# A change to a kernel

A Trainium2 kernel in Tile. Each change is traced through the code before it is run; then its result is given, and at the end why.

## The inputs

From the reference program:

~~~python
D_MODEL = 2048
BATCH = 1
SEQ = 256
DEPTH = 2
N_A_LAYERS = max(1, DEPTH // 2)
N_B_LAYERS = DEPTH - N_A_LAYERS
S5_GROUP_CH = 16
S5_GROUPS = D_MODEL // S5_GROUP_CH
S5_STATE = 64
HEAD_DIM = 128
N_HEADS = D_MODEL // HEAD_DIM
N_KV_HEADS = 4
DILATED_PATTERNS = ((128, 1), (512, 4), (2048, 16))
N_GROUPS = len(DILATED_PATTERNS)
FFN_HIDDEN = ((8 * D_MODEL // 3 + 255) // 256) * 256
EPS = 1e-6
NEG_INF = -1e30
kernel_name = "yoco_s5_dilated_attention_hybrid"
_drawn_inputs = setup_inputs
def setup_inputs(seed: int = 0) -> dict:
    key = jax.random.key(seed)
    ks = jax.random.split(key, 24)
    f32 = jnp.float32
    def nrm(k, shape, scale):
        return jax.random.normal(k, shape, f32) * scale
    na, nbl, D, F = N_A_LAYERS, N_B_LAYERS, D_MODEL, FFN_HIDDEN
    G, P, C = S5_GROUPS, S5_STATE, S5_GROUP_CH
    x = nrm(ks[0], (BATCH, SEQ, D), 1.0)
    n_idx = jnp.arange(P, dtype=f32)
    s5_lam_re = -0.5 + nrm(ks[1], (na, G, P), 0.01)
    s5_lam_im = math.pi * n_idx + nrm(ks[2], (na, G, P), 0.01)
    s5_log_dt = jax.random.uniform(ks[3], (na, G), f32, math.log(1e-3), math.log(1e-1))
    s5_b_re = nrm(ks[4], (na, G, P, C), (2 * C) ** -0.5)
    s5_b_im = nrm(ks[5], (na, G, P, C), (2 * C) ** -0.5)
    s5_c_re = nrm(ks[6], (na, G, C, P), (2 * P) ** -0.5)
    s5_c_im = nrm(ks[7], (na, G, C, P), (2 * P) ** -0.5)
    s5_d = nrm(ks[8], (na, D), 1.0)
    s5_w_glu = nrm(ks[9], (na, D, 2 * D), D ** -0.5)
    a_norm_mix = 1.0 + nrm(ks[10], (na, D), 0.02)
    ffn_norm = 1.0 + nrm(ks[11], (DEPTH, D), 0.02)
    ffn_w_in = nrm(ks[12], (DEPTH, D, 2 * F), D ** -0.5)
    ffn_w_out = nrm(ks[13], (DEPTH, F, D), F ** -0.5)
    b_norm_mix = 1.0 + nrm(ks[14], (nbl, D), 0.02)
    attn_w_q = nrm(ks[15], (nbl, D, N_GROUPS * N_HEADS * HEAD_DIM), D ** -0.5)
    attn_w_o = nrm(ks[16], (nbl, N_HEADS * HEAD_DIM, D), (N_HEADS * HEAD_DIM) ** -0.5)
    kv_norm = 1.0 + nrm(ks[17], (D,), 0.02)
    w_kv = nrm(ks[18], (D, 2 * N_KV_HEADS * HEAD_DIM), D ** -0.5)
    final_norm = 1.0 + nrm(ks[19], (D,), 0.02)
    return {"x": x, "s5_lam_re": s5_lam_re, "s5_lam_im": s5_lam_im, "s5_log_dt": s5_log_dt,
            "s5_b_re": s5_b_re, "s5_b_im": s5_b_im, "s5_c_re": s5_c_re, "s5_c_im": s5_c_im,
            "s5_d": s5_d, "s5_w_glu": s5_w_glu, "a_norm_mix": a_norm_mix,
            "ffn_norm": ffn_norm, "ffn_w_in": ffn_w_in, "ffn_w_out": ffn_w_out,
            "b_norm_mix": b_norm_mix, "attn_w_q": attn_w_q, "attn_w_o": attn_w_o,
            "kv_norm": kv_norm, "w_kv": w_kv, "final_norm": final_norm}
def setup_inputs(seed=0):
    import zlib
    import numpy as np
    out = dict(_drawn_inputs(seed))
    spreads = {}
    factors = {'s5_lam_re': 8.0,
     's5_b_re': 3.469,
     's5_b_im': 3.482,
     's5_c_re': 3.502,
     's5_c_im': 3.472,
     'a_norm_mix': 6.004,
     'ffn_norm': 2.867,
     'b_norm_mix': 8.0,
     'kv_norm': 8.0,
     'final_norm': 2.913}
    for name, (base, spread) in spreads.items():
        noise = np.random.default_rng([zlib.crc32(name.encode()), seed]).standard_normal(out[name].shape)
        drawn = base * np.exp(spread * noise) if base else spread * noise
        out[name] = jnp.asarray(drawn.astype(out[name].dtype))
    for name, factor in factors.items():
        out[name] = (out[name] * factor).astype(out[name].dtype)
    return out
~~~

## The kernel

This version passes the check below. Parts that the changes do not touch are left out, as marked.

~~~python
import math
from contextlib import ExitStack
import numpy as np
import concourse.bass as bass
import concourse.tile as tile
from concourse import mybir
F32 = mybir.dt.float32
F32R = mybir.dt.float32r
I32 = mybir.dt.int32
AF = mybir.ActivationFunctionType
ALU = mybir.AluOpType
PSUM = bass.MemoryType.PSUM
D = 2048
T = 256
KT = D // 128
FH = 5632
HD = 128
NH = 16
# ... lines 19 to 27 stand in the diff
    p = np.arange(128)
    c[:, C_ID:C_ID + 128] = np.eye(128, dtype=np.float32)
# ... lines 30 to 39 stand in the diff
        sm = s[:, 128 * m:128 * m + 128]
        ok1 = (t >= sm) & (t % 4 == sm % 4)
        ok2 = (t >= sm) & (t % 16 == sm % 16)
        ok = np.concatenate([ok0, ok1, ok2], axis=1)
        c[:, C_MK + 512 * m:C_MK + 512 * m + 512] = np.where(ok, 0.0, NEG)
    return c
def layouts(i):
    f = lambda v: np.ascontiguousarray(v)
# ... lines 48 to 54 stand in the diff
    o["gcol"] = f(np.concatenate([v.reshape(16, 128).T for v in vs], axis=1))
# ... lines 56 to 66 stand in the diff
    o["glu"] = f(pairs(i["s5_w_glu"][0], 4))
    o["kv"] = f(cols(i["w_kv"], 1))
    q = i["attn_w_q"][0].reshape(8, 2, 128, 12, 512)[:, :, :, [b for p in QPAIRS for b in p]]
    o["wq"] = f(q.reshape(8, 2, 128, 6, 1024).transpose(3, 0, 2, 1, 4).reshape(6, 8, 128, 2048))
    o["wo"] = f(cols(i["attn_w_o"][0], 2))
# ... lines 72 to 74 left out
    o["gf"] = f(i["final_norm"].reshape(1, 2048))
    return o
def bc(ap, shape, axes):
    for a in axes:
        ap = ap.unsqueeze(a)
    return ap.broadcast_to(list(shape))
class Trunk:
    LA = 2
    NRAW = 3
    PLAIN = 8
# ... lines 85 to 91 left out
    def bank(self, i):
        return self.p_ps.tile([128, 512], F32, tag=f"b{i}", name=self.nm("b"))
    def acc(self):
        self.n_acc += 1
        return self.bank(self.n_acc % 6)
    def misc(self):
        self.n_misc += 1
        return self.bank(6 + self.n_misc % 2)
    def scr(self):
        return self.p_scr.tile([128, 1024], F32, tag="scr", name=self.nm("scr"))
    def wtile(self, tag, dt=F32R):
        return self.p_w.tile([128, 1024], dt, tag=tag, name=self.nm(tag))
    def ztile(self, i, dt=F32R):
        return self.p5.tile([128, 4096], dt, tag=f"z{i}", name=self.nm("z"))
# ... lines 106 to 116 left out
    def tr(self, out, in_, n=128):
        self.nc.tensor.transpose(out, in_, self.ident[:n, :n])
    def setup(self):
        ctx, tc = self.ctx, self.tc
        self.p_c = ctx.enter_context(tc.tile_pool(name="const", bufs=1))
        self.p_w = ctx.enter_context(tc.tile_pool(name="w", bufs=3))
        self.p_x = ctx.enter_context(tc.tile_pool(name="x", bufs=1))
        self.p_xt = ctx.enter_context(tc.tile_pool(name="xt", bufs=1))
        self.p_scr = ctx.enter_context(tc.tile_pool(name="scr", bufs=2))
# ... lines 126 to 132 stand in the diff
        self.r_end = self.p_c.tile([128, 2, 4], F32, name="r_end")
        self.rq = self.p_c.tile([128, 2], F32, name="rq")
        self.p_ps = ctx.enter_context(tc.tile_pool(name="ps", bufs=1, space=PSUM))
        self.n_acc, self.n_misc = 1, 0
    def exp_steps(self, out, x, t, n, r, p):
        I = lambda v: v.bitcast(I32)
        ln2h, ln2l = 0.693359375, -2.12194440e-4
        st = []
        st.append(lambda: self.ts(x, x, 87.0, -87.0, ALU.min, ALU.max))
        st.append(lambda: self.ts(t, x, 1.4426950408889634, MAGIC, ALU.mult, ALU.add))
        st.append(lambda: self.ts(n, t, MAGIC, None, ALU.subtract))
        st.append(lambda: self.ts(I(t), I(t), 23, None, ALU.logical_shift_left))
        st.append(lambda: self.stt(r, n, -ln2h, x, ALU.mult, ALU.add))
        st.append(lambda: self.ts(I(t), I(t), 127 << 23, None, ALU.add))
        st.append(lambda: self.stt(r, n, -ln2l, r, ALU.mult, ALU.add))
        cs = [0.00138889, 0.00836914, 0.04166714, 0.16666506, 0.49999998, 1.0]
        st.append(lambda: self.ts(p, r, cs[0], None, ALU.mult))
        for c in cs[1:]:
            st.append(lambda c=c: self.stt(p, p, c, r, ALU.add, ALU.mult))
        st.append(lambda: self.stt(out, p, 1.0, t, ALU.add, ALU.mult))
        return st
    def s5_load(self):
        nc, a = self.nc, self.a
        p5 = self.p5 = self.s5ctx.enter_context(self.tc.tile_pool(name="s5", bufs=1))
        par = self.wtile("hi", F32)
        self.par, self.dgn = par[:, 0:192], par[:, 192:320]
        nc.sync.dma_start(par[:, 0:320], a["par"])
# ... lines 160 to 184 stand in the diff
        def small(w, keep=False):
            i = next(i for i, u in enumerate(used[keep]) if u + w <= 1024)
            used[keep][i] += w
            return pools[keep][i][:, used[keep][i] - w:used[keep][i]]
        self.small = small
    def cmul(self, eng, out, ar, ais, x, xs, t1, t2):
        eng.tensor_tensor(t1, ar, x, ALU.mult)
        eng.tensor_tensor(t2, ais, xs, ALU.mult)
        eng.tensor_tensor(out, t1, t2, ALU.add)
    def s5_homes(self):
        homes = [[self.bank(i), 0] for i in (0, 1, 2, 3)]
        def ps(w):
            h = next(h for h in homes if h[1] + w <= 512)
# ... lines 198 to 200 left out
        self.den, self.li2 = ps(64), self.small(64)
        self.nc.scalar.activation(self.den, self.par[:, 0:64], AF.Square)
        self.nc.scalar.activation(self.li2, self.par[:, 64:128], AF.Square)
    def s5_params(self, rms):
        nc = self.nc
        tt, ts, stt = self.tt, self.ts, self.stt
        mul, add, sub = ALU.mult, ALU.add, ALU.subtract
        I = lambda v: v.bitcast(I32)
        ins, ps, den, l2 = self.small, self.psmall, self.den, self.li2
# ... lines 210 to 213 left out
        kk = ps(64)
# ... lines 215 to 218 left out
        tt(zz, lr, dt, mul)
        e_ops = self.exp_steps(mag, zz, t, n, r, p)
        pio = []
        pio.append(lambda: tt(ang, li, dt, mul))
        pio.append(lambda: ts(k2, ang, 1.0 / math.pi, MAGIC, mul, add))
        pio.append(lambda: tt(den, den, l2, add))
        pio.append(lambda: ts(kk, k2, MAGIC, None, sub))
        pio.append(lambda: ts(I(k2), I(k2), 31, None, ALU.logical_shift_left))
        pio.append(lambda: stt(ang, kk, -3.140625, ang, mul, add))
        pio.append(lambda: stt(ap_[:, 64:128], kk, -9.676535897932e-4, ang, mul, add))
        pio.append(lambda: nc.vector.reciprocal(dens, den))
        pio.append(lambda: ts(I(az[:, 0:64]), I(ap_[:, 64:128]), 1, 1, ALU.logical_shift_left, ALU.logical_shift_right))
        pio.append(lambda: nc.vector.tensor_copy(app[:, 64:128], ap_[:, 64:128]))
        pio.append(lambda: ts(app[:, 0:64], az[:, 0:64], -1.0, math.pi / 2, mul, add))
        pio.append(lambda: ts(ap_[:, 0:64], az[:, 0:64], -1.0, math.pi / 2, mul, add))
        pio.append(lambda: tt(az, app, ap_, mul))
        cs = [2.60184171e-06, -1.98073914e-04, 8.33302476e-03, -1.66666567e-01]
        pio.append(lambda: ts(pp, az, cs[0], None, mul))
        for c in cs[1:]:
            pio.append(lambda c=c: stt(pp, pp, c, az, add, mul))
        pio.append(lambda: stt(pp, pp, 1.0, ap_, add, mul))
# ... lines 240 to 244 left out
        lam = self.lam = self.small(768, True).rearrange("p (k r q) -> p k r q", k=4, r=3)
# ... lines 246 to 251 left out
        def by(o, c, x, n):
            sh = [128, n, 2, 64]
            self.cmul(nc.vector, o, bc(c[:, 0], sh, [1, 1]), bc(c[:, 1], sh, [1, 1]), x[:, :, 1:3], x[:, :, 0:2], kv(t1, n), kv(t2, n))
        tt(lam[:, 0, 1:3], bc(mags, S3, [1]), pp.rearrange("p (r q) -> p r q", r=2), mul)
        ts(lam[:, 0, 0], lam[:, 0, 2], -1.0, None, mul)
        nc.vector.tensor_copy(low[:, 0], lam[:, 0, 1:3])
        ts(nr[:, 0], lam[:, 0, 1], -1.0, None, add)
        ts(nr[:, 2], lam[:, 0, 1], -1.0, 1.0, mul, add)
        nc.vector.tensor_copy(nr[:, 1], lam[:, 0, 2])
        by(lam[:, 1:2, 1:3], low[:, 0], lam[:, 0:1], 1)
        u1, u2 = [v.rearrange("p (r q) -> p r q", r=2) for v in (app, az)]
        tt(u1, bc(lr, S3, [1]), nr[:, 0:2], mul)
        ts(lam[:, 1, 0], lam[:, 1, 2], -1.0, None, mul)
        nc.vector.tensor_copy(low[:, 1], lam[:, 1, 1:3])
        tt(u2, bc(li, S3, [1]), nr[:, 1:3], mul)
        tt(u1, u1, u2, add)
        by(lam[:, 2:4, 1:3], low[:, 1], lam[:, 0:2], 2)
        tt(fx, u1, bc(dens, S3, [1]), mul)
        ts(lam[:, 2:4, 0], lam[:, 2:4, 2], -1.0, None, mul)
        rms()
        g = self.g = self.bank(7).rearrange("p (j r q) -> p j r q", j=4, r=2)
        nc.vector.tensor_copy(g[:, 3], fx)
        by(g[:, 2::-1], fx, lam[:, 0:3], 3)
    def s5_chunk_powers(self, eng):
        mul = ALU.mult
        lam = self.lam
        sm = [self.small(w, True) for w in (768, 128, 128)]
# ... lines 279 to 282 left out
        eng.tensor_copy(cp[0][:, 0:2], lam[:, 3, 1:3])
        eng.tensor_copy(cp[0][:, 2], lam[:, 3, 0])
        def prod(o, x, y):
            eng.tensor_tensor(tmp[0], bc(cp[x][:, 0, :], [128, 2, 64], [1]), cp[y][:, 0:2], mul)
            eng.tensor_tensor(tmp[1], bc(cp[x][:, 1, :], [128, 2, 64], [1]), cp[y][:, 1::-1], mul)
            eng.tensor_tensor(cp[o][:, 0, :], tmp[0][:, 0, :], tmp[1][:, 0, :], ALU.subtract)
            eng.tensor_tensor(cp[o][:, 1, :], tmp[0][:, 1, :], tmp[1][:, 1, :], ALU.add)
            eng.tensor_scalar(cp[o][:, 2, :], cp[o][:, 1, :], -1.0, None, mul)
        prod(1, 0, 0)
        yield
# ... lines 293 to 296 left out
        return self.zt[k // 2][:, c:c + 1024].rearrange("p (k t) -> p k t", k=4)
    def s5(self, st):
        nc, a = self.nc, self.a
        tt, ts = self.tt, self.ts
        mul, add, sub = ALU.mult, ALU.add, ALU.subtract
# ... lines 302 to 308 stand in the diff
        self.s5_homes()
        nc.scalar.activation(ngb, self.gb, AF.Copy, scale=-1.0)
        rss = self.ss
        for e in range(4):
            c = slice(1024 * e, 1024 * e + 1024)
            nc.scalar.activation(self.rows[:, c], self.rows[:, c], AF.Square, accum_out=rss[:, e // 2, e % 2:e % 2 + 1])
        pool.tensor_tensor(bt[:, 0], bt[:, 0], self.gb, mul)
        pool.tensor_tensor(bt[:, 1], bt[:, 1], ngb, mul)
        dgn = self.dgn
        pool.tensor_tensor(dgn[:, 0:64], dgn[:, 0:64], dgn[:, 64:128], mul)
# ... lines 319 to 326 stand in the diff
            tt(r, rss[:, :, 0], rss[:, :, 1], add)
            ts(r, r, 1.0 / D, EPS, mul, add)
            nc.scalar.activation(r, r, AF.Sqrt)
        self.s5_params(rms)
# ... lines 331 to 365 stand in the diff
            qs = slice(16 * k + q0, 16 * k + q0 + n)
            sh = [128, n, 2, 16]
            w, ops = wt(k, q0, n), []
            for j in range(5):
                if j < 4:
                    ops += [lambda j=j: tt(w4(t1p[j % 2], n), bc(self.g[:, j, 0, qs], sh, [2, 2]), bq[:, qs, 0:2], mul),
                            lambda j=j: tt(w4(dtmp[j % 2], n), bc(self.g[:, j, 1, qs], sh, [2, 2]), bq[:, qs, 1:3], mul)]
                if j > 0:
                    ops.append(lambda j=j - 1: tt(w[:, :, :, j, :], w4(t1p[j % 2], n), w4(dtmp[j % 2], n), add))
            return ops
        def v_trans(u, bs):
            k, e = u // 2, u % 2
            for f in range(2):
                ps = self.bank(bs[f])
                for i in range(4):
                    self.tr(ps[:, 128 * i:128 * i + 128], wt(k, 8 * e + 4 * f + i)[:, 0].rearrange("p r j c -> p (r j c)"))
                nc.scalar.copy(wT[e][:, 4 * f:4 * f + 4, :], ps.rearrange("p (q m) -> p q m", q=4))
        half = lambda n: slice(64 * n, 64 * n + 64)
        def v_build(u):
            q0, e = 8 * u, u % 2
            pv = [self.bank(2 + ri) for ri in range(2)]
            for i in range(8):
# ... lines 388 to 427 stand in the diff
            ops = ls[0][0:2]
            for x, y in zip(ls, ls[1:]):
                ops += [x[2], y[1], x[3], y[0]] if one else [x[2], y[0], x[3], y[1]]
# ... lines 431 to 440 stand in the diff
            cps[h] = self.bank(b)[:, 0:384].rearrange("p (k r q) -> p k r q", k=4, r=3)
            nc.scalar.copy(cps[h], self.cpa[:, :, :, 32 * h:32 * h + 32])
        def l2(h, t):
            qs = slice(32 * h, 32 * h + 32)
            ta, tb = [w.rearrange("p (r q) -> p r q", r=2) for w in (t[:, 0:64], self.ctmp[:, 64 * h:64 * h + 64])]
# ... lines 446 to 461 stand in the diff
                while n < len(others) and n * len(ops) <= i * len(others):
                    others[n]()
                    n += 1
                f()
            for f in others[n:]:
                f()
        zs = {}
        def t_part(k, bs):
            py = [self.bank(b) for b in bs]
            for e in range(2):
                for i in range(4):
# ... lines 473 to 479 stand in the diff
        def s_part(k, py):
            for e in range(2):
                for i in range(4):
                    for ri in range(2):
                        for h in range(2):
# ... lines 485 to 493 stand in the diff
                                     py[g].rearrange("p (i j c) -> p i j c", i=8, j=4), AF.Gelu_apprx_tanh)
            zs[k] = z.rearrange("p j i g c -> p j (i g c)")
        full = self.full = lambda k: usw[:, 16 * k:16 * k + 16, :].rearrange("p q n -> p (q n)").rearrange("p (k t) -> p k t", k=4)
        def z_part(k, bs, plain):
            lo = []
            for e in range(2):
                pt = self.bank(bs[e])
                for j in range(4):
                    self.tr(pt[:, 128 * j:128 * j + 128], zs[k][:, j, 128 * e:128 * e + 128])
                v = lambda x, e=e: x.rearrange("p k (j n) -> p k j n", j=4)[:, 2 * e:2 * e + 2]
                src = pt.rearrange("p (j h n) -> p h j n", j=4, h=2)
                if plain:
                    nc.scalar.copy(v(full(k)), src)
                else:
                    hi, low = [v(self.zv(k, hl)) for hl in range(2)]
                    nc.scalar.copy(hi, src)
                    lo.append(lambda low=low, src=src, hi=hi: tt(low, src, hi.bitcast(F32), sub))
            return lo
        def z_split(k):
            hi, low = [self.zv(k, hl) for hl in range(2)]
            nc.scalar.copy(hi, full(k))
            pool.tensor_tensor(low, full(k), hi.bitcast(F32), sub)
        ws = [self.rawtile() for _ in range(3)] + [(za[:, 3072:4096], zb[:, 3072:4096])]
        def wt(k, q0, n=1):
            w, q0 = (ws[3][q0 // 8], q0 % 8) if k == 3 else (ws[k], q0)
            return w[:, 128 * q0:128 * (q0 + n)].rearrange("p (q r j c) -> p q r j c", q=n, r=2, j=4)
        th = [tz[:, 2048 * h:2048 * h + 2048].rearrange("p (m x) -> p m x", m=4) for h in range(2)]
        for u in range(6):
            go(w_build(u // 2, 8 * (u % 2), 8))
            if u < 4:
                v_trans(u, (0, 1))
            if 0 < u < 5:
# ... lines 526 to 531 stand in the diff
        q_build(0)
        q_build(1)
        next(st)
        go(l1([0, 1], dve))
        go(l2(0, self.bank(1)), w_build(3, 0, 8) + w_build(3, 8, 8))
        v_trans(6, (0, 0))
        v_build(6)
        py = [t_part(0, (1, 7))]
        v_trans(7, (0, 0))
        v_build(7)
        t1p[1] = t1p[0]
        coefs(1, 4)
        q_build(2)
# ... lines 545 to 566 stand in the diff
        next(st)
        go(l3(3))
        for i in range(2):
            self.zt[i] = self.ztile(i)
        lo = z_part(2, (2, 3), False)
        next(st)
        py.append(t_part(3, (4, 6)))
        next(st)
        go(lo)
        s_part(3, py[3])
        lo3 = []
        self.later(0, lambda: lo3.extend(z_part(3, (4, 6), False)))
        self.later(1, lambda: go(lo3))
# ... lines 580 to 583 left out
    def stream(self, jobs):
        nc = self.nc
        steps = [(jb, i) for jb in jobs for i in range(len(jb["ks"]))]
# ... lines 587 to 590 left out
        def load(u):
            if 2 * u >= n_steps:
                return
            jb, i = steps[2 * u]
            raws[u] = self.rawtile()
            jb["load"](raws[u], jb["ks"][i])
        def split(n):
            if n >= n_steps:
                return
            jb, i = steps[n]
            raw = raws[n // 2][:, 1024 * (n % 2):1024 * (n % 2) + 1024]
            pool = self.p_w4 if self.LA == 3 and n % 4 == 3 else self.p_w
            hi, lo = [pool.tile([128, 1024], F32R, tag=t, name=self.nm(t)) for t in ("hi", "lo")]
            if jb.get("gain") is None:
                nc.scalar.copy(hi, raw)
                self.tt(lo, raw, hi.bitcast(F32), ALU.subtract)
            else:
                gk = jb["gain"](jb["ks"][i])
                nc.scalar.activation(hi, raw, AF.Copy, scale=gk)
                self.stt(lo, raw, gk, hi.bitcast(F32), ALU.mult, ALU.subtract)
            parts[n] = (hi, lo)
# ... lines 612 to 614 left out
        def mm(n, m, bs=(0, 1)):
            jb, i = steps[n]
            hi, lo = parts[n]
            k = jb["ks"][i]
            first, last = i == 0, i == len(jb["ks"]) - 1
            if first:
                jb["ps"][m] = [self.acc(), self.acc()]
            ps = jb["ps"][m]
            xh, xl = jb["lhs"](0, k, m), jb["lhs"](1, k, m)
            for b in bs:
                c = slice(512 * b, 512 * b + 512)
                nc.tensor.matmul(ps[b], xh, hi[:, c], start=first, stop=False)
                nc.tensor.matmul(ps[b], xh, lo[:, c], start=False, stop=False)
# ... lines 628 to 653 stand in the diff
            split(n)
        self.step_n = self.PLAIN
        yield
        for n in range(self.PLAIN, n_steps):
            self.step_n = n
            jb, i = steps[n]
            nk = len(jb["ks"])
            if i == 0:
                jb["ps"] = {}
                if "start" in jb:
                    jb["start"]()
# ... lines 665 to 675 left out
            elif i == nk - 1:
                mm(n, 0)
                jb["evac"](0, jb["ps"][0])
                for bs in jb.get("banks", [(0, 1)]):
                    mm(n - 1, 1, bs)
                    mm(n, 1, bs)
                jb["evac"](1, jb["ps"][1])
                if "end" in jb:
                    jb["end"]()
# ... lines 685 to 690 left out
            yield
# ... lines 692 to 694 left out
    def later(self, d, f):
        self.tasks.setdefault(self.step_n + d, []).append(f)
    def loader(self, name, i):
        return lambda raw, k: self.nc.sync.dma_start(raw, self.a[name][i, k // 2])
    def split_t(self, dst, src):
        self.nc.scalar.copy(dst(0), src)
        self.tt(dst(1), src, dst(0).bitcast(F32), ALU.subtract)
    def turn(self, d, rate, blocks):
        nc = self.nc
        def some(src, out, q):
            for a in range(4):
                nc.vector.transpose(out[32 * q:32 * q + 32, :, 32 * a:32 * a + 32], src[32 * a:32 * a + 32, :, q, :])
        def parts(out, dst):
            nc.scalar.copy(dst(0), out)
            nc.gpsimd.tensor_tensor(dst(1), out, dst(0).bitcast(F32), ALU.subtract)
        for i, (src, out, dst) in enumerate(blocks):
            src = src.rearrange("p (k q c) -> p k q c", k=4, q=4)
            if len(out.shape) == 2:
                out = out.rearrange("p (k t) -> p k t", k=4)
            for q in range(4):
                self.later(d + int((4 * i + q) / rate), lambda src=src, out=out, q=q: some(src, out, q))
            if dst is not None:
                self.later(d + int((4 * i + 3) / rate), lambda out=out, dst=dst: parts(out, dst))
    def x_dst(self, b, m):
        xt = self.xt
        return lambda hl: xt[:, hl, 4 * b:4 * b + 4, 128 * m:128 * m + 128]
# ... lines 721 to 726 left out
    def new_xt(self):
        self.xt = self.p_xt.tile([128, 2, 16, 256], F32R, tag="xt", name=self.nm("xt"))
    def rms(self):
# ... lines 730 to 732 left out
        self.ts(self.r, self.r, 1.0 / D, EPS, ALU.mult, ALU.add)
# ... lines 734 to 736 left out
    def xt_lhs(self):
        return lambda hl, k, m: self.xt[:, hl, k, 128 * m:128 * m + 128]
    def glu_jobs(self):
        nc = self.nc
        jobs = []
        for i in range(4):
            def evac(m, ps, i=i):
                x = self.x
                c = slice(512 * i, 512 * i + 512)
# ... lines 746 to 752 left out
            jb = dict(ks=list(range(16)), evac=evac, load=self.loader("glu", i),
                      lhs=lambda hl, k, m: self.zv(k // 4, hl)[:, k % 4, 128 * m:128 * m + 128])
            jobs.append(jb)
# ... lines 756 to 758 left out
    def ffn_jobs(self, layer, last):
# ... lines 760 to 767 left out
        def gain():
            self.gf = self.p_xt.tile([128, 2048], F32, tag="xt", name="gf")
            nc.gpsimd.dma_start(self.gf, a["gf"][0].partition_broadcast(128))
        jobs = []
        for i in range(11):
            def evac(m, ps, i=i):
                rm = self.r[:, m:m + 1]
                sh = self.scr()
# ... lines 776 to 827 left out
    def finish(self, ps):
# ... lines 829 to 835 left out
        def scale(m, b):
# ... lines 837 to 864 left out
    def attn_jobs(self):
# ... lines 866 to 876 left out
        def t4(src, dst):
            pt = s.misc()
            for e in range(4):
                s.tr(pt[:, 128 * e:128 * e + 128], src[:, 128 * e:128 * e + 128])
            nc.scalar.copy(dst, pt.rearrange("p (e t) -> p e t", e=4))
        def kv_evac(m, ps):
            k = s.scr()[:, 0:512]
            r = s.r[:, m:m + 1]
            nc.scalar.activation(k, ps[0], AF.Copy, scale=r)
            nc.scalar.activation(s.v[:, 0, m, :], ps[1], AF.Copy, scale=r)
            s.stt(s.v[:, 1, m, :], ps[1], r, s.v[:, 0, m, :].bitcast(F32), ALU.mult, ALU.subtract)
            s.turn(1 + 4 * m, 1, [(k, s.ktr[:, :, 128 * m:128 * m + 128], None)])
        def head(hd, d):
            kv, e = hd // 4, hd % 4
            st = {}
            def scores(ms):
                for m in ms:
                    rows = slice(128 * m, 128 * m + 128)
                    q, kt = s.qt[kv], s.ktr
                    ps = s.misc()
                    nc.tensor.matmul(ps[:, 0:256], q[:, 0, e, rows], kt[:, kv, :], start=True, stop=True)
                    nc.tensor.matmul(ps[:, 256:384], q[:, 1, e, rows], kt[:, kv, rows], start=True, stop=True)
                    nc.tensor.matmul(ps[:, 384:512], q[:, 2, e, rows], kt[:, kv, rows], start=True, stop=True)
# ... lines 900 to 904 left out
                    st[m] = (p, c)
            def norms():
                for m in range(2):
                    p, c = st[m]
                    rows = slice(128 * m, 128 * m + 128)
# ... lines 910 to 913 left out
            def ptr():
                ps = s.misc()
                for sb in range(2):
                    for m in range(2):
                        s.tr(ps[:, 256 * sb + 128 * m:256 * sb + 128 * m + 128], st[m][0][:, 128 * sb:128 * sb + 128])
                pt = st["pt"] = s.p_a.tile([128, 2, 512], F32R, tag="pt", name=s.nm("pt"))
                s.split_t(lambda hl: pt[:, hl, :], ps)
            def pv():
                ps = s.misc()
                for sb in range(2):
                    for i, (x, y) in enumerate(((0, 0), (0, 1), (1, 0))):
                        nc.tensor.matmul(ps[:, 0:256], s.v[:, x, sb, 128 * kv:128 * kv + 128],
                                         st["pt"][:, y, 256 * sb:256 * sb + 256], start=(sb == 0 and i == 0),
# ... lines 927 to 932 left out
            s.later(d + 4, pv)
# ... lines 934 to 936 left out
        for i, pair in enumerate(QPAIRS):
            def q_evac(m, ps, i=i, pair=pair):
                qb = s.scr()
                turns = []
                for b in range(2):
                    g, kv = pair[b] // 4, pair[b] % 4
                    q = qb[:, 512 * b:512 * b + 512]
                    nc.scalar.activation(q, ps[b], AF.Copy, scale=s.rq[:, m:m + 1])
                    if kv not in s.qt:
                        s.qt[kv] = s.p_a.tile([128, 3, 4, 256], F32, tag="qt", name=s.nm("qt"))
                    dst = s.qt[kv][:, g, :, 128 * m:128 * m + 128]
                    if pair[b] in ON_VECTOR:
                        turns.append((q, dst, None))
                    else:
                        s.later(1 + m, lambda q=q, dst=dst: t4(q, dst))
# ... lines 952 to 959 left out
            jobs.append(dict(ks=list(range(16)), evac=q_evac, end=q_end, load=s.loader("wq", i),
                             gain=lambda k: s.gcol[:, 48 + k:49 + k], lhs=s.xt_lhs()))
        for i in range(2):
            jobs.append(dict(ks=list(range(16)), evac=s.res_evac(i, True),
# ... lines 964 to 968 left out
    def run(self):
# ... lines 970 to 973 left out
        st = self.stream(jobs)
        self.s5(st)
        for _ in st:
# ... lines 977 to 982 left out
def kernel(**inputs):
    import concourse.bacc as _bacc
    from concourse.bass_utils import run_bass_kernel_spmd as _run
    nc = _bacc.Bacc("TRN2", target_bir_lowering=False, num_devices=1)
    arrays = {f"in_{k}": v for k, v in layouts({k: np.asarray(v) for k, v in inputs.items()}).items()}
    a = {k[3:]: nc.dram_tensor(k, v.shape, mybir.dt.from_np(v.dtype), kind="ExternalInput").ap()
         for k, v in arrays.items()}
    out = nc.dram_tensor("out_0", (128, 2, D), F32, kind="ExternalOutput").ap()
# ... lines 991 to 994 stand in the diff
~~~

## The check

Each version is built for the chip and then run in the instruction-level simulator with its race detector on. The run must end, and the outputs must be finite and agree with the reference within bounds. A version can fail by a data race, a semaphore race, a deadlock, NaN or inf, wrong values, a read of memory that it has not written, or a refusal by the build. The simulator fills memory that was never written with NaN and refuses most reads of bytes that still belong to an earlier tile. Tile gives a tile its slot at its first write; tiles of one tag take their slots in the order in which the code first writes them, while other ready work may be reordered; a deadlock over slots is found when the kernel is built.

## Change 1, to the kernel above

~~~diff
--- before.py
+++ after.py
@@ -19,9 +19,11 @@
 EPS = 1e-6
 NEG = -1e30
 MAGIC = 12582912.0
-C_ID, C_MC, C_MJ, C_MD, C_MK = 0, 128, 144, 400, 464
+C_ID, C_MC, C_MJ, C_MD, C_MK = 0, 128, 144, 400, 480
 C_W = C_MK + 1024
 ON_VECTOR = (0, 4, 2, 6)
+CHUNK = np.arange(64) % 16 * 4 + np.arange(64) // 16
+BACK = np.concatenate([[-1], np.arange(48, 63), np.arange(64)])
 QPAIRS = [(0, 4), (8, 1), (5, 9), (2, 6), (10, 3), (7, 11)]
 def constants():
     c = np.zeros((128, C_W), np.float32)
@@ -30,10 +32,10 @@
     c[:, C_MC:C_MC + 16] = (p[:, None] % 16 == np.arange(16)[None, :]) & ((p[:, None] // 16) % 4 == 3)
     for m in range(2):
         c[:, C_MJ + 128 * m:C_MJ + 128 * m + 128] = 2 * m + p[:, None] // 64 == (p[None, :] // 16) % 4
-    c[:, C_MD:C_MD + 64] = p[:, None] % 64 == np.arange(64)[None, :]
-    ck = np.arange(64)
+    c[:, C_MD:C_MD + 80] = p[:, None] % 64 == BACK[None, :]
+    ck = CHUNK
     for m in range(2):
-        j, n = 2 * m + p // 64, p % 64
+        j, n = 2 * m + p // 64, CHUNK[p % 64]
         t = (4 * n + j)[:, None]
         s = (4 * ck[None, :] + np.arange(4)[:, None]).reshape(1, 256)
         ok0 = (t - s >= 0) & (t - s <= 128)
@@ -48,7 +50,7 @@
     o = {"consts": constants()}
     pair = lambda v: v.reshape(64, 2, 64).transpose(1, 2, 0).reshape(128, 64)
     dt = np.broadcast_to(i["s5_log_dt"][0].reshape(64, 2, 1), (64, 2, 64))
-    col = lambda v: np.broadcast_to(v.reshape(2, 1, 32, 2, 16), (2, 4, 32, 2, 16)).transpose(3, 1, 4, 0, 2).reshape(128, 64)
+    col = lambda v: np.broadcast_to(v.reshape(2, 2, 1, 16, 2, 16), (2, 2, 4, 16, 2, 16)).transpose(1, 2, 5, 0, 4, 3).reshape(128, 64)
     o["par"] = f(np.concatenate([pair(i["s5_lam_re"][0]), pair(i["s5_lam_im"][0]), pair(dt), col(i["s5_d"][0]),
                                  col(i["a_norm_mix"][0])], axis=1))
     vs = [i["a_norm_mix"][0], i["ffn_norm"][0], i["ffn_norm"][1], i["b_norm_mix"][0], i["kv_norm"]]
@@ -56,11 +58,12 @@
     b = np.stack([i["s5_b_re"][0], i["s5_b_im"][0]]).reshape(2, 64, 2, 64, 16)
     o["bt"] = f(b.transpose(2, 3, 0, 1, 4).reshape(128, 2048))
     c = np.stack([i["s5_c_re"][0], i["s5_c_im"][0]]).reshape(2, 64, 2, 16, 64)
-    o["ct"] = f(c.transpose(2, 4, 3, 0, 1).reshape(128, 2048))
+    o["ct"] = f(c.transpose(2, 4, 0, 1, 3).reshape(128, 2048))
     g = np.broadcast_to(i["a_norm_mix"][0].reshape(64, 2, 1, 16), (64, 2, 64, 16))
     o["gb"] = f(g.transpose(1, 2, 0, 3).reshape(128, 1024))
-    x = i["x"][0]
-    o["xu"] = f(x.reshape(64, 4, 64, 2, 16).transpose(3, 1, 4, 2, 0).reshape(128, 4096))
+    x = i["x"][0].reshape(64, 4, 2048)[CHUNK]
+    u = x.reshape(64, 4, 64, 2, 16).transpose(3, 1, 4, 2, 0).reshape(128, 64, 64)
+    o["xu"] = f(np.concatenate([np.zeros_like(u[:, :, :1]), u[:, :, BACK[1:]]], axis=2).reshape(128, 5120))
     o["xr"] = f(x.reshape(64, 2, 2, 2048).transpose(2, 0, 1, 3).reshape(128, 4096))
     pairs = lambda w, n: w.reshape(-1, 2, 128, 2, n, 512).transpose(4, 0, 2, 1, 3, 5).reshape(n, -1, 128, 2048)
     cols = lambda w, n: w.reshape(-1, 2, 128, n, 1024).transpose(3, 0, 2, 1, 4).reshape(n, -1, 128, 2048)
@@ -126,7 +129,7 @@
         self.cst = self.p_c.tile([128, C_MK], F32, name="cst")
         self.ident = self.cst[:, C_ID:C_ID + 128]
         self.maskc = self.cst[:, C_MC:C_MC + 16]
-        self.md = self.cst[:, C_MD:C_MD + 64]
+        self.md = self.cst[:, C_MD:C_MD + 80]
         self.gcol = self.p_c.tile([128, 80], F32, name="gcol")
         self.ss = self.p_c.tile([128, 2, 4], F32, name="ss")
         self.r = self.p_c.tile([128, 2], F32, name="r")
@@ -160,25 +163,24 @@
         za, zb = [self.ztile(i, F32) for i in range(2)]
         self.za, self.zb = za, zb
         self.bt = za[:, 0:3072].rearrange("p (r x) -> p r x", r=3)
-        self.ct = zb[:, 0:3072].rearrange("p (c r q) -> p c r q", c=16, r=3)
+        self.ct = zb[:, 0:3072].rearrange("p (r q c) -> p r q c", r=3, q=64)
         self.gb = self.wtile("lo", F32)
         nc.scalar.dma_start(self.gb, a["gb"])
         nc.scalar.dma_start(za[:, 0:2048], a["bt"])
         nc.scalar.dma_start(self.cst, a["consts"][:, 0:C_MK])
-        self.vs = p5.tile([128, 64, 2, 64], F32, name="vs")
+        self.vs = p5.tile([128, 2, 64, 64], F32, name="vs")
         self.qp = p5.tile([128, 2, 4096], F32, name="qp")
-        self.dtmp = p5.tile([128, 2, 512], F32, name="dtmp")
         self.rows = self.qp[:, 1]
         for e in range(4):
             c = slice(1024 * e, 1024 * e + 1024)
             nc.sync.dma_start(self.rows[:, c], a["xr"][:, c])
-        xw = self.p_xt.tile([128, 2, 64, 64], F32, tag="xt", name="xw")
-        self.upp, self.usw = xw[:, 0], xw[:, 1]
-        uf = self.upp.rearrange("p q n -> p (q n)")
+        xw = self.p_xt.tile([128, 9216], F32, tag="xt", name="xw")
+        uf = xw[:, 0:5120]
+        self.upp, self.usw = [v.rearrange("p (q n) -> p q n", q=64) for v in (uf, xw[:, 5120:9216])]
         for e in range(4):
-            c = slice(1024 * e, 1024 * e + 1024)
+            c = slice(1280 * e, 1280 * e + 1280)
             nc.sync.dma_start(uf[:, c], a["xu"][:, c])
-        nc.sync.dma_start(self.ct[:, :, 1:3, :], a["ct"].rearrange("p (c r q) -> p c r q", c=16, r=2))
+        nc.sync.dma_start(zb[:, 1024:3072], a["ct"])
         nc.sync.dma_start(self.gcol, a["gcol"])
         pools = {True: [self.scr() for _ in range(2)], False: [self.wtile(w, F32) for w in ("hi", "lo")]}
         used = {k: [0] * len(v) for k, v in pools.items()}
@@ -302,7 +304,7 @@
         upp, usw, bt, ct, vs, za, zb = self.upp, self.usw, self.bt, self.ct, self.vs, self.za, self.zb
         dve, pool = nc.vector, nc.gpsimd
         tz = self.p_x.tile([128, 4096], F32, tag="x", name="tz")
-        pool.memset(vs[:, 0], 0.0)
+        pool.memset(vs[:, 0, 0, 0:1], 0.0)
         pool.memset(tz, 0.0)
         ngb = za[:, 3072:4096]
         nc.scalar.activation(self.rq[:, 0:1], vs[:, 0, 0, 0:1], AF.Sqrt)
@@ -319,8 +321,8 @@
         dm = self.wtile("lo", F32)
         pool.tensor_tensor(dm.rearrange("p (q c) -> p q c", c=16), bc(self.maskc, [128, 64, 16], [1]),
                            bc(dgn[:, 0:64], [128, 64, 16], [2]), mul)
-        rhs = self.small(128)
-        rt = self.small(64)
+        rhs = self.small(160)
+        rt = self.small(80)
         r = self.r
         nc.scalar.activation(bt[:, 2], bt[:, 0], AF.Copy, scale=-1.0)
         def rms():
@@ -331,35 +333,36 @@
         dve.reciprocal(r, r)
         psr = self.bank(5)
         for m in range(2):
-            h = rhs[:, 64 * m:64 * m + 64]
+            h = rhs[:, 80 * m:80 * m + 80]
             nc.scalar.activation(h, self.md, AF.Copy, scale=r[:, m:m + 1])
-            nc.tensor.matmul(psr[:, 0:64], self.cst[:, C_MJ + 128 * m:C_MJ + 128 * m + 128], h,
+            nc.tensor.matmul(psr[:, 0:80], self.cst[:, C_MJ + 128 * m:C_MJ + 128 * m + 128], h,
                              start=(m == 0), stop=(m == 1))
-        nc.scalar.copy(rt, psr[:, 0:64])
+        nc.scalar.copy(rt, psr[:, 0:80])
         powers = self.s5_chunk_powers(pool)
         next(powers)
         for k in range(4):
             qs = slice(16 * k, 16 * k + 16)
-            pool.tensor_tensor(upp[:, qs, :], upp[:, qs, :], bc(rt, [128, 16, 64], [1]), mul)
-            nc.sync.dma_start(usw[0:64, qs, :], upp[64:128, qs, :])
-            nc.sync.dma_start(usw[64:128, qs, :], upp[0:64, qs, :])
+            pool.tensor_tensor(upp[:, qs, :], upp[:, qs, :], bc(rt, [128, 16, 80], [1]), mul)
+            nc.sync.dma_start(usw[0:64, qs, :], upp[64:128, qs, 0:64])
+            nc.sync.dma_start(usw[64:128, qs, :], upp[0:64, qs, 0:64])
         next(powers, None)
-        nc.scalar.activation(ct[:, :, 0, :], ct[:, :, 2, :], AF.Copy, scale=-1.0)
+        nc.scalar.activation(ct[:, 0], ct[:, 2], AF.Copy, scale=-1.0)
         ptmp = self.wtile("lo", F32)
         ptmp = [ptmp[:, 512 * c:512 * c + 512] for c in range(2)]
-        dtmp = [self.dtmp[:, c] for c in range(2)]
+        dtmp = self.wtile("hi", F32)
+        dtmp = [dtmp[:, 512 * c:512 * c + 512] for c in range(2)]
         t1p = [self.bank(6), self.bank(4)]
         cp = self.cp
         bq = bt.rearrange("p r (q c) -> p q r c", c=16)
-        qv = [self.qp[:, k // 2, 2048 * (k % 2):2048 * (k % 2) + 2048].rearrange("p (m r q) -> p m r q", r=2, q=16)
+        qv = [self.qp[:, k // 2, 2048 * (k % 2):2048 * (k % 2) + 2048].rearrange("p (r q m) -> p r q m", r=2, q=16)
               for k in range(4)]
         def q_build(k):
             qs = slice(16 * k, 16 * k + 16)
-            sh = [128, 16, 2, 16]
-            v4 = lambda v: v.rearrange("p (c r q) -> p c r q", c=16, r=2)
+            sh = [128, 2, 16, 16]
+            v4 = lambda v: v.rearrange("p (r q c) -> p r q c", r=2, q=16)
             for t in range(4):
-                self.cmul(pool, qv[k][:, 16 * t:16 * t + 16], bc(self.lam[:, t, 1, qs], sh, [1, 1]),
-                          bc(self.lam[:, t, 2, qs], sh, [1, 1]), ct[:, :, 1:3, qs], ct[:, :, 0:2, qs], v4(ptmp[0]), v4(ptmp[1]))
+                self.cmul(pool, qv[k][:, :, :, 16 * t:16 * t + 16], bc(self.lam[:, t, 1, qs], sh, [1, 3]),
+                          bc(self.lam[:, t, 2, qs], sh, [1, 3]), ct[:, 1:3, qs], ct[:, 0:2, qs], v4(ptmp[0]), v4(ptmp[1]))
         wT = [self.wtile(w, F32).rearrange("p (q m) -> p q m", q=8) for w in ("hi", "lo")]
         w4 = lambda v, n: v[:, 0:32 * n].rearrange("p (q r c) -> p q r c", r=2, c=16)
         def w_build(k, q0, n):
@@ -388,40 +391,42 @@
                 for ri in range(2):
                     for g2 in range(2):
                         nc.tensor.matmul(pv[ri][half(g2), 64 * i:64 * i + 64], wT[e][half(ri), i, half(g2)],
-                                         (upp if ri == g2 else usw)[half(ri), q0 + i, :], start=True, stop=True,
+                                         (upp if ri == g2 else usw)[half(ri), q0 + i, 0:64], start=True, stop=True,
                                          tile_position=(64 * ri, 64 * g2))
             for ri in range(2):
-                nc.scalar.copy(vs[:, 1:64, ri, q0:q0 + 8].rearrange("p n q -> p q n"),
-                               pv[ri].rearrange("p (q n) -> p q n", q=8)[:, :, 0:63])
+                nc.scalar.copy(vs[:, ri, q0:q0 + 8], pv[ri].rearrange("p (q n) -> p q n", q=8))
         kt = self.wtile("hi", F32)
         def k_build(h, b):
             kk = self.bank(b)
             nc.tensor.matmul(kk, self.ident, dm[:, 512 * h:512 * h + 512], start=True, stop=False)
-            for i in range(32):
-                q = 32 * h + i
+            for i in range(16):
                 for ri in range(2):
-                    for g2 in range(2):
-                        nc.tensor.matmul(kk[half(g2), 16 * i:16 * i + 16],
-                                         wt(q // 16, q % 16)[half(g2), 0, ri].rearrange("p j c -> p (j c)"),
-                                         ct[half(g2), :, 1 + ri, q], start=False, stop=(i == 31 and ri == 1),
-                                         tile_position=(64 * g2, 64 * g2))
+                    for i2 in range(2):
+                        for g2 in range(2):
+                            nc.tensor.matmul(kk[half(i2), 256 * g2 + 16 * i:256 * g2 + 16 * i + 16],
+                                             wt(2 * h + i2, i)[half(g2), 0, ri].rearrange("p j c -> p (j c)"),
+                                             ct[half(g2), 1 + ri, 32 * h + 16 * i2 + i], start=False,
+                                             stop=(i == 15 and ri == 1), tile_position=(64 * g2, 64 * i2))
             nc.scalar.copy(kt[:, 512 * h:512 * h + 512], kk)
+        def t_build(h):
             for jp in range(4):
                 s_ = 16 * (3 - jp)
                 for g2 in range(2):
-                    nc.sync.dma_start(th[h][64 * g2:64 * g2 + 64 - s_, jp],
-                                      kt[64 * g2 + s_:64 * g2 + 64, 512 * h:512 * h + 512])
-        def level(k, src, dst, ns, coef, eng, n, q0=0, nq=16):
-            qs = slice(16 * k + q0, 16 * k + q0 + nq)
-            sh = [128, ns, 2, nq]
-            x, o = vs[:, src, :, qs], vs[:, dst, :, qs]
-            ta, tb = [v[:, 0:2 * nq * ns].rearrange("p (s r q) -> p s r q", r=2, q=nq)
+                    for i2 in range(2):
+                        nc.sync.dma_start(th[h][64 * g2:64 * g2 + 64 - s_, jp, 256 * i2:256 * i2 + 256],
+                                          kt[64 * i2 + s_:64 * i2 + 64, 512 * h + 256 * g2:512 * h + 256 * g2 + 256])
+        def level(k, src, dst, coef, eng, n):
+            qs = slice(16 * k, 16 * k + 16)
+            ns = src.stop - src.start
+            sh = [128, 2, 16, ns]
+            x, o = vs[:, :, qs, src], vs[:, :, qs, dst]
+            ta, tb = [v[:, 0:32 * ns].rearrange("p (r q s) -> p r q s", r=2, q=16)
                       for v in ((t1p[n % 2], dtmp[n % 2]) if eng is dve else ptmp)]
             a_ = cp[coef][:, :, qs]
             if eng is dve:
-                a_ = cps[k // 2][:, coef, :, 16 * (k % 2) + q0:16 * (k % 2) + q0 + nq]
-            return [lambda: eng.tensor_tensor(ta, bc(a_[:, 0], sh, [1, 1]), x, mul),
-                    lambda: eng.tensor_tensor(tb, bc(a_[:, 1:3], sh, [1]), x[:, :, ::-1, :], mul),
+                a_ = cps[k // 2][:, coef, :, 16 * (k % 2):16 * (k % 2) + 16]
+            return [lambda: eng.tensor_tensor(ta, bc(a_[:, 0], sh, [1, 3]), x, mul),
+                    lambda: eng.tensor_tensor(tb, bc(a_[:, 1:3], sh, [3]), x[:, ::-1], mul),
                     lambda: eng.tensor_tensor(ta, ta, o, add),
                     lambda: eng.tensor_tensor(o, ta, tb, add)]
         def pipe(ls, one=False):
@@ -431,10 +436,9 @@
             return ops + ls[-1][2:4]
         def l1(ks, eng):
             ls = []
-            for i in range(1, 4):
-                ns = 16 if i < 3 else 15
+            for src, dst in ((slice(16, 32), slice(32, 48)), (slice(32, 48), slice(48, 64)), (slice(48, 63), slice(1, 16))):
                 for n, k in enumerate(ks):
-                    ls.append(level(k, slice(i, 4 * ns + i - 3, 4), slice(i + 1, 4 * ns + i - 2, 4), ns, 0, eng, n))
+                    ls.append(level(k, src, dst, 0, eng, n))
             return pipe(ls) if len(ks) > 1 else sum(ls, [])
         cps = {}
         def coefs(h, b):
@@ -446,16 +450,14 @@
             a_ = cps[h][:, 3]
             ops = []
             for s in range(1, 15):
-                x, o = vs[:, 4 * s, :, qs], vs[:, 4 * s + 4, :, qs]
+                x, o = vs[:, :, qs, s], vs[:, :, qs, s + 1]
                 ops += [lambda x=x: tt(ta, bc(a_[:, 0], [128, 2, 32], [1]), x, mul),
                         lambda x=x: tt(tb, a_[:, 1:3], x[:, ::-1, :], mul),
                         lambda o=o: tt(ta, ta, o, add),
                         lambda o=o: tt(o, ta, tb, add)]
             return ops
-        def l3_level(k, i, eng, q0=0, nq=16):
-            return level(k, slice(4, 61, 4), slice(4 + i, 61 + i, 4), 15, i - 1, eng, i, q0, nq)
         def l3(k):
-            return pipe([l3_level(k, i, dve) for i in range(1, 4)], True)
+            return pipe([level(k, slice(1, 16), slice(16 * i + 1, 16 * i + 16), i - 1, dve, i) for i in range(1, 4)], True)
         def go(ops, others=()):
             n = 0
             for i, f in enumerate(ops):
@@ -473,7 +475,7 @@
                     for h in range(2):
                         q = 16 * k + 8 * e + 4 * h + i
                         for g2 in range(2):
-                            nc.tensor.matmul(py[g2][half(h), 64 * (4 * e + i):64 * (4 * e + i) + 64], upp[half(g2), q, :],
+                            nc.tensor.matmul(py[g2][half(h), 64 * (4 * e + i):64 * (4 * e + i) + 64], upp[half(g2), q, 16:80],
                                              th[k // 2][half(g2), :, 16 * (q % 32):16 * (q % 32) + 16],
                                              start=(e == 0 and i == 0), stop=False, tile_position=(64 * g2, 64 * h))
             return py
@@ -485,9 +487,9 @@
                             q = 8 * e + 4 * h + i
                             for g2 in range(2):
                                 nc.tensor.matmul(py[g2][half(h), 64 * (4 * e + i):64 * (4 * e + i) + 64],
-                                                 vs[half(g2), :, ri, 16 * k + q], qv[k][half(g2), :, ri, q], start=False,
+                                                 vs[half(g2), ri, 16 * k + q], qv[k][half(g2), ri, q], start=False,
                                                  stop=(e == 1 and i == 3 and ri == 1), tile_position=(64 * g2, 64 * h))
-            z = upp[:, 16 * k:16 * k + 16, :].rearrange("p q n -> p (q n)")
+            z = upp[:, 16 * k:16 * k + 16, :].rearrange("p q n -> p (q n)")[:, 0:1024]
             z = z.rearrange("p (j i g c) -> p j i g c", j=4, i=8, g=2)
             for g in range(2):
                 nc.scalar.activation(z[:, :, :, g].rearrange("p j i c -> p i j c"),
@@ -526,6 +528,7 @@
                 v_build(u - 1)
         coefs(0, 5)
         k_build(0, 1)
+        t_build(0)
         for u in (4, 5):
             v_trans(u, (0, 0))
             v_build(u)
@@ -545,22 +548,23 @@
         go(l1([3], pool))
         go(l3(0))
         s_part(0, py[0])
+        py.append(t_part(1, (2, 3)))
+        z_part(0, (1, 7), True)
+        go(l3(1))
+        next(st)
+        s_part(1, py[1])
         k_build(1, 0)
         q_build(3)
         next(st)
-        py.append(t_part(1, (2, 3)))
-        z_part(0, (1, 7), True)
-        go(l3(1))
-        s_part(1, py[1])
+        t_build(1)
+        next(st)
+        z_part(1, (2, 3), True)
         go(l1([2], dve))
         next(st)
         next(st)
-        z_part(1, (2, 3), True)
-        next(st)
+        go(l2(1, t1p[0]))
         next(st)
         py.append(t_part(2, (2, 3)))
-        go(l2(1, t1p[0]))
-        next(st)
         next(st)
         go(l3(2))
         s_part(2, py[2])
@@ -628,26 +632,32 @@
             for b in bs:
                 c = slice(512 * b, 512 * b + 512)
                 nc.tensor.matmul(ps[b], xl, hi[:, c], start=False, stop=last)
-        def plain(n):
+        def plain(n, ms):
             jb, i = steps[n]
-            if i == 0:
-                jb["ps"] = {m: [self.bank(b) for b in bs] for m, bs in enumerate(((0, 5), (1, 7)))}
             k = jb["ks"][i]
-            for m in range(2):
+            for m in ms:
+                if i == 0:
+                    jb.setdefault("ps", {})[m] = [self.bank(b) for b in ((1, 7), (0, 5))[m]]
                 for b in range(2):
                     c = 1024 * (n % 2) + 512 * b
                     nc.tensor.matmul(jb["ps"][m][b], self.full(k // 4)[:, k % 4, 128 * m:128 * m + 128],
                                      raws[n // 2][:, c:c + 512], start=(i == 0), stop=False)
-            if n % 2 == 1:
+            if n % 2 == 1 and 1 in ms:
                 del raws[n // 2]
                 load(n // 2 + self.NRAW)
         for u in range(self.NRAW - 1):
             load(u)
         yield
+        for n in range(2):
+            plain(n, (0,))
+        yield
         load(self.NRAW - 1)
         yield
-        for n in range(self.PLAIN):
-            plain(n)
+        for n in range(2):
+            plain(n, (1,))
+        yield
+        for n in range(2, self.PLAIN):
+            plain(n, (0, 1))
             yield
         n_split = self.PLAIN + self.LA
         for n in range(self.PLAIN, n_split):
@@ -991,4 +1001,6 @@
     with tile.TileContext(nc) as tc:
         trunk(tc, a, out)
     r = _run(nc, [arrays], core_ids=[0]).results[0]["out_0"]
-    return np.ascontiguousarray(r.reshape(2, 64, 2, D).transpose(1, 2, 0, 3).reshape(1, T, D))
+    y = np.empty((64, 2, 2, D), r.dtype)
+    y[CHUNK] = r.reshape(2, 64, 2, D).transpose(1, 2, 0, 3)
+    return y.reshape(1, T, D)
~~~

### Trace

1. Hunks in order.
- Constants: `C_MK` 464→480, `md` 80 wide, new `CHUNK` and `BACK` (80 entries).
- `constants`: `md` built from `BACK`; masks use `CHUNK`.
- `layouts`: `col` partition order (i2, j, c), column (h, g2, i); `ct` as (r, q, c); `xu` 5120 wide; `x` permuted.
- `s5_load`: `vs` is [128,2,64,64]; pool `s5` loses `dtmp`; `xw` grows to 9216 columns (tag `xt`); `ct` loaded to `zb[:, 1024:3072]`.
- `s5`: memset narrowed to `vs[:, 0, 0, 0:1]`; `rhs` 160, `rt` 80; bank 5 holds 80 columns; `dtmp` becomes a tag `hi` tile; `qv` as (r, q, m).
- `v_build` writes 64 columns of `vs`; `k_build` gets `i2` and a new `tile_position`; DMAs move to `t_build`.
- `level`, `l1`, `l2`, `l3`, `t_part`, `s_part`, `z`: new indices.
- Schedule reordered; `plain(n, ms)` on banks (1,7) and (0,5); more yields.
- Output un-permuted.

2. Who writes `vs` after the narrower memset? The Sqrt reads `vs[:, 0, 0, 0:1]`, exactly the memset element. `v_build(u)` copies `vs[:, ri, q0:q0 + 8]`, all 64 columns, with u=0..7 covering q 0..63. Column 0 comes from `upp[..., 0]`, which is the zero column of `xu` times `rt[:, 0]`; `BACK[0] = -1` matches no partition, so `md` column 0 and `rt[:, 0]` are 0. Every read byte has a writer.

3. Do the indices agree? Position n holds chunk `n%16*4 + n//16`. Column c of `upp` holds position `BACK[c]`: columns 1..15 hold positions 48..62 (chunks 3, 7, …, 59), columns 16..63 positions 0..47, so column 16 is chunk 0, column 32 chunk 1, column 48 chunk 2. Column c of `vs` thus holds the chunk before position c: position 1 is chunk 4 and gets chunk 3; position 16 is chunk 1 and gets chunk 0. `l1` runs 16:32→32:48→48:64, then 48:63→1:16; `l2` chains columns 1..15; `l3` adds 1:16 into 17:32, 33:48, 49:64. This is the old stride-4 scheme relabelled. `t_part` reads `upp[..., 16:80]`, positions 0..63. The recurrence is consistent.

4. Does `z` overwrite live `upp` data? Block k spans 16×80 = 1280 columns; `z` takes the first 1024, after `t_part(k)` and the `v_build` calls for that block were traced. Tile orders the write behind those reads.

5. Does `dtmp` on tag `hi` (bufs=3) close a slot cycle? Tiles in code order: `par`, small pool tile, `dtmp`, `wT[0]`, `kt`. `dtmp` is first written in `w_build(0)`, taking the third slot. `wT[0]` needs one release: `par` is last read in `s5_params` and the `dm` product, before any `w_build`. `kt` is first written in `k_build(0)`, while `wT[0]` and `dtmp` stay live; the small tile holds `rhs` or `rt` and parameter scratch, all read before `k_build(0)`, so it releases. `dtmp` lives to `l3(3)`. The `split` tiles follow. Yields: 1 + 1 + 1 + 1 + 6 + 1 = 11; `next(st)` calls in `s5`: one early, seven in the hunk, three after = 11, if the first yield is consumed in lines 970 to 973 or similar, which are left out. The eleventh step issues the `split` calls after `go(l3(3))` in DVE program order. No cycle shows.

6. Bank tags in the new schedule. `plain(0,(0,))` opens banks 1 and 7 after `z_part(0, (1, 7), True)` and holds them; `l2(0, self.bank(1))` and `coefs(0, 5)` are earlier. `plain(0,(1,))` opens banks 0 and 5 at the third `next(st)` of the hunk, after `k_build(1, 0)` has copied bank 0 to `kt` and after `l3(1)`, the last reader of `cps[0]` in bank 5. `plain(2)` reads `full(0)`, k=4 onward reads `full(1)`, written by `z_part(1)` earlier. These close.

7. Space: `xt` grows by 1024×4 = 4096 bytes, `s5` shrinks by 4096 bytes, `cst` grows by 64 bytes. `small` grows by 48 columns; the other `small` widths stand partly in lines left out, so that sum cannot be formed.

8. `k_build` values. `dm` column is 512h + 16·(16·g2 + i) + c, partition (i2, j, c); `col` is built with the same orders, and feature index h·1024 + i2·512 + i·32 + g2·16 + c matches q = 32h + 16·i2 + i. `t_build` moves `kt[64*i2 + s_ …, 512h + 256*g2 …]` to `th[h][64*g2 …, jp, 256*i2 …]`, column 16·(q%32), as `t_part` reads it. The arithmetic is right.

9. `k_build` PSUM writes. Before, `tile_position=(64 * g2, 64 * g2)` wrote `kk[half(g2), …]`: row tile 0 wrote partitions 0..63, row tile 64 wrote 64..127, so different quadrants. Now `tile_position=(64 * g2, 64 * i2)` writes `kk[half(i2), 256 * g2 + 16 * i : +16]`. By hand, h=0, i=0, ri=0:
- i2=0, g2=0: row tile 0, partitions 0..63, columns 0:16, bank 1.
- i2=0, g2=1: row tile 64, partitions 0..63, columns 256:272, bank 1.
- i2=1, g2=0: row tile 0, partitions 64..127, columns 0:16.
- i2=1, g2=1: row tile 64, partitions 64..127, columns 256:272.
At i=8 the columns are 128:144 and 384:400; at i=15, 240:256 and 496:512. On every trip two consecutive matmuls from different row tiles hit the same bank and the same quadrants.

10. Does anything separate them? `kk = self.bank(b)` is one tile, one bank; no other instruction lies between g2=0 and g2=1, and Tile gives two TensorE instructions queue order only, with no semaphore. The Trainium skill, "TensorE: Matmul & The Clock Gate", states that matmuls start and end in program order but that those in distinct row groups run concurrently, a few nanoseconds apart. The Trainium skill, "PSUM — Partial Sum Buffer", states that different row tiles cannot access one bank at the same time, that software must synchronise them, and that two such writes of one tiling mode into one bank × quadrant raise the collision error at four or more fp32 columns; here there are 16. Disjoint columns do not help. The suspicion stands as a bank conflict.

11. Other tiled matmuls: `v_build` gives each row tile `ri` its own bank `pv[ri]`; `t_part` and `s_part` give row tile g2 its own `py[g2]`. Only `k_build` breaks that pattern.

12. Engine legality: `pool` uses `ptmp`, `cp`, `vs`, all SBUF. In DVE `level`, the `tb` product reads one PSUM input (`cps`), and `tt(ta, ta, o)` one PSUM input; no instruction takes two.

13. Weighing. Indices, writers, bank tags and slots close on printed lines; the `small` budget and the yield alignment rest partly on unseen lines and show no fault. The conflict of step 9 is present on every schedule, first at `k_build(0, 1)`, i=0, ri=0, i2=0, between g2=0 and g2=1. The forecast is a failure by a PSUM bank conflict in bank 1.

Verdict before the run: it fails with a data race (chance of passing: 22 in 100).

### Result

The version failed with a data race.

~~~text
PsumBankConflict: PSUM bank conflict (core 0): PE WRITE(b_43_518) and the earlier PE WRITE(b_43_518) both use PSUM bank 1, partitions 0-31, and nothing orders them: the earlier instruction is PE instruction #164 and engine PE is only synchronized with PE instructions through #130. PSUM collision: two Tensor Engine matmuls from different row tiles (stationary operands at SBUF partitions 0 and 64, tiling mode 64x64) write the same PSUM bank quadrant (partitions 0-63 and 0-63) without ordering. The PE array runs different row tiles of one tiling mode concurrently; on trn2 this is NRT error 1004 (PSUM_COLLISION) at 4 or more fp32 columns per matmul and silently wrong sums at 1-2 columns.
Prior Instruction I-520 :  PE Matmult wait:S[DMAHW4_49]>=32 out=[dt.float32@b_43_518_set:[[512, 64], [1, 16]]] in=[dt.float32@z_3_87_set+1024:[[4096, 64], [1, 16]], dt.float32@raw_23_249_set:[[2048, 64], [1, 64]]] start_tensor_calc=False stop_tensor_calc=False tile_size=(64, 64) tile_position=(0, 0) 
Current Instruction I-521 :  PE Matmult out=[dt.float32@b_43_518_set+256:[[512, 64], [1, 16]]] in=[dt.float32@z_3_87_set+263168:[[4096, 64], [1, 16]], dt.float32@raw_23_249_set+131072:[[2048, 64], [1, 64]]] start_tensor_calc=False stop_tensor_calc=False tile_size=(64, 64) tile_position=(64, 0) 
~~~

## Trying a fix

Steps 9 and 10 found it: I-520 is `g2=0` at `tile_position=(0, 0)`, I-521 is `g2=1` at `(64, 0)` with output offset 256, both in `b_43_518`, bank 1. Giving each row tile its own bank keeps the new `kt` layout and all four tile positions.

~~~diff
--- before.py
+++ after.py
@@ -397,16 +397,20 @@
                 nc.scalar.copy(vs[:, ri, q0:q0 + 8], pv[ri].rearrange("p (q n) -> p q n", q=8))
         kt = self.wtile("hi", F32)
-        def k_build(h, b):
-            kk = self.bank(b)
-            nc.tensor.matmul(kk, self.ident, dm[:, 512 * h:512 * h + 512], start=True, stop=False)
+        def k_build(h, bs):
+            kk = [self.bank(b) for b in bs]
+            for g2 in range(2):
+                c = 512 * h + 256 * g2
+                nc.tensor.matmul(kk[g2][:, 0:256], self.ident, dm[:, c:c + 256], start=True, stop=False)
             for i in range(16):
                 for ri in range(2):
                     for i2 in range(2):
                         for g2 in range(2):
-                            nc.tensor.matmul(kk[half(i2), 256 * g2 + 16 * i:256 * g2 + 16 * i + 16],
+                            nc.tensor.matmul(kk[g2][half(i2), 16 * i:16 * i + 16],
                                              wt(2 * h + i2, i)[half(g2), 0, ri].rearrange("p j c -> p (j c)"),
                                              ct[half(g2), 1 + ri, 32 * h + 16 * i2 + i], start=False,
                                              stop=(i == 15 and ri == 1), tile_position=(64 * g2, 64 * i2))
-            nc.scalar.copy(kt[:, 512 * h:512 * h + 512], kk)
+            for g2 in range(2):
+                c = 512 * h + 256 * g2
+                nc.scalar.copy(kt[:, c:c + 256], kk[g2][:, 0:256])
         def t_build(h):
             for jp in range(4):
@@ -528,5 +532,5 @@
                 v_build(u - 1)
         coefs(0, 5)
-        k_build(0, 1)
+        k_build(0, (1, 0))
         t_build(0)
         for u in (4, 5):
@@ -554,5 +558,5 @@
         next(st)
         s_part(1, py[1])
-        k_build(1, 0)
+        k_build(1, (0, 5))
         q_build(3)
         next(st)
~~~

In tiling mode 64x64, row tile 0 now writes only `kk[0]` and row tile 64 only `kk[1]`, while the two column tiles in a bank keep separate quadrants. Bank 0 is free before `v_trans(4, (0, 0))`, and bank 5 is free after `l3(1)`, before `plain` likely takes it. No SBUF is added. The main risk is a later fault that the conflict hid, such as a wrong index; steps 3 and 8 make that unlikely. Chance of passing: 85 in 100.

The patched version passed the check.

The run confirms the cure: each row tile now has its own bank, on trn2 rules as checked, though the patched version was not run on a chip. All four tile positions and the `kt` layout stay. It gives up a free bank at each `k_build` and one identity matmul and copy over 512 columns, now two of each over 256. The bank pairs were tested together, and no other printed place needs the mend.

## Why change 1 failed

The rule that decides the case comes from the Trainium skill, "PSUM — Partial Sum Buffer": different row tiles of one tiling mode may not write one bank × quadrant at the same time, and software must synchronise them. The original kernel also had both row tiles in one bank, but `kk[half(g2), …]` with `(64 * g2, 64 * g2)` kept them on different quadrants, which the check accepted.

A chip would be harmed too: the same page reports the collision error from 4 fp32 columns per matmul, and these write 16 (not run on a chip).

The trace in hindsight. Steps 9 and 10 decided it.

Step 5 counts rightly: the hunk holds seven `next(st)` calls, so `s5` shows 1 + 7 + 3 = 11 against 11 yields before the streaming loop. Its condition is false: lines 970 to 973 stand before `st = self.stream(jobs)`. The eleventh call still follows `go(l3(3))` and issues the splits; no yield need be consumed elsewhere.

Step 6 is right: `plain(0,(1,))` runs at the third `next(st)` of the hunk, because `s5` consumes the first yield itself, which contradicts step 5's condition. Step 1's "more yields" is true only of the `yield` statements in the text: the old stream also yielded 1 + 1 + 8 + 1 = 11 times before the streaming loop.

Steps 5 and 7 rested on left-out lines. The patched version keeps those SBUF tiles, widths and yields, settling both for the check.

To carry over. When a change alters `tile_position` or the output slice of tiled matmuls, list the row tile, bank and output partitions of each matmul that may be in flight with another. Two row tiles of one tiling mode that write one bank quadrant with nothing to order them can collide even at disjoint columns. A PSUM tile for each row tile avoids this; the original kernel passed the check with one bank by keeping the row tiles on different quadrants.
